# A change to a kernel

A Trainium2 kernel in Tile. Each change is traced through the code before it is run; then its result is given, and at the end why.

## The inputs

From the reference program:

~~~python
D_MODEL = 2048
BATCH = 1
SEQ = 256
DEPTH = 1
DEC_BATCH = 8
DEC_SEQ = 1
PAST_LEN = 2048
PAGE_SIZE = 128
N_MLSTM_HEADS = 4
MLSTM_DK = D_MODEL // 8
MLSTM_DV = D_MODEL // 4
MLSTM_QK = N_MLSTM_HEADS * MLSTM_DK
MLSTM_V = N_MLSTM_HEADS * MLSTM_DV
MLSTM_CHUNK = 64
HEAD_DIM = 64
N_Q_HEADS = D_MODEL // HEAD_DIM
N_KV_HEADS = 4
GROUP = N_Q_HEADS // N_KV_HEADS
ATT_Q = N_Q_HEADS * HEAD_DIM
ATT_KV = N_KV_HEADS * HEAD_DIM
WINDOW = 128
ROT_DIM = HEAD_DIM // 4
ROPE_THETA = 500000.0
D_FF = 11 * D_MODEL // 4
CONV_WIDTH = 3
EPS = 1e-6
D_IN = 2 * MLSTM_QK + 2 * MLSTM_V + 2 * N_MLSTM_HEADS + ATT_Q + 2 * ATT_KV + 2 * D_MODEL
kernel_name = "hybrid_mlstm_swa_sink_convffn_step"
_drawn_inputs = setup_inputs
def setup_inputs(seed: int = 0) -> dict:
    key = jax.random.key(seed)
    ks = jax.random.split(key, 24)
    f32 = jnp.float32
    L = DEPTH
    def nrm(k, shape, s):
        return jax.random.normal(k, shape, f32) * s
    return {
        "x_prompt": nrm(ks[0], (BATCH, SEQ, D_MODEL), 1.0),
        "x_sample": nrm(ks[1], (DEC_BATCH, DEC_SEQ, D_MODEL), 1.0),
        "state_mlstm_c": nrm(ks[2], (L, DEC_BATCH, N_MLSTM_HEADS, MLSTM_DV, MLSTM_DK), 0.1),
        "state_mlstm_n": nrm(ks[3], (L, DEC_BATCH, N_MLSTM_HEADS, MLSTM_DK), 0.1),
        "state_mlstm_m": nrm(ks[4], (L, DEC_BATCH, N_MLSTM_HEADS), 0.5),
        "cache_swa_k": nrm(ks[5], (L, DEC_BATCH, WINDOW, N_KV_HEADS, HEAD_DIM), 1.0),
        "cache_swa_v": nrm(ks[6], (L, DEC_BATCH, WINDOW, N_KV_HEADS, HEAD_DIM), 1.0),
        "state_ffn_conv": nrm(ks[7], (L, DEC_BATCH, CONV_WIDTH - 1, 2 * D_FF), 1.0),
        "g_pre_mix": 1.0 + nrm(ks[8], (L, D_MODEL), 0.05),
        "w_in": nrm(ks[9], (L, D_MODEL, D_IN), D_MODEL ** -0.5),
        "b_if": jnp.concatenate([-1.0 + nrm(ks[10], (L, N_MLSTM_HEADS), 0.1),
                                 3.0 + nrm(ks[11], (L, N_MLSTM_HEADS), 0.1)], axis=-1),
        "attn_sinks": nrm(ks[12], (L, N_Q_HEADS), 0.5),
        "w_branch_a": nrm(ks[13], (L, MLSTM_V, D_MODEL), MLSTM_V ** -0.5),
        "w_branch_b": nrm(ks[14], (L, ATT_Q, D_MODEL), ATT_Q ** -0.5),
        "w_out": nrm(ks[15], (L, D_MODEL, D_MODEL), D_MODEL ** -0.5),
        "g_post_mix": 1.0 + nrm(ks[16], (L, D_MODEL), 0.05),
        "g_pre_ffn": 1.0 + nrm(ks[17], (L, D_MODEL), 0.05),
        "w_up": nrm(ks[18], (L, D_MODEL, 2 * D_FF), D_MODEL ** -0.5),
        "w_conv": nrm(ks[19], (L, CONV_WIDTH, 2 * D_FF), CONV_WIDTH ** -0.5),
        "b_conv": nrm(ks[20], (L, 2 * D_FF), 0.02),
        "w_down": nrm(ks[21], (L, D_FF, D_MODEL), D_FF ** -0.5),
        "g_post_ffn": 1.0 + nrm(ks[22], (L, D_MODEL), 0.05),
    }
def setup_inputs(seed=0):
    import zlib
    import numpy as np
    out = dict(_drawn_inputs(seed))
    spreads = {}
    factors = {'attn_sinks': 4.85, 'b_conv': 3.44}
    for name, (base, spread) in spreads.items():
        noise = np.random.default_rng([zlib.crc32(name.encode()), seed]).standard_normal(out[name].shape)
        drawn = base * np.exp(spread * noise) if base else spread * noise
        out[name] = __import__('jax').numpy.asarray(drawn.astype(out[name].dtype))
    for name, factor in factors.items():
        out[name] = (out[name] * factor).astype(out[name].dtype)
    return out
~~~

## The kernel

This version passes the check below. Parts that the changes do not touch are left out, as marked.

~~~python
from contextlib import ExitStack
import numpy as np
import concourse.bacc as bacc
import concourse.bass as bass
import concourse.tile as tile
from concourse import mybir
from concourse.bass_utils import run_bass_kernel_spmd
F32 = mybir.dt.float32
F32R = mybir.dt.float32r
AF = mybir.ActivationFunctionType
ALU = mybir.AluOpType
AX = mybir.AxisListType
PSUM = bass.MemoryType.PSUM
D = 2048
TP = 256
NB = 8
NT = TP + NB
KT = D // 128
DFF = 5632
FT = DFF // 128
EPS = 1e-6
PAST = 2048
NEG = -1.0e30
C_COS, C_SIN, C_MASK, C_UO, C_MGT, C_NEG3, C_SNK, C_SNKS, C_LEN = 0, 264, 528, 912, 1168, 1296, 1680, 1712, 1714
F_W, F_PAST, F_LEN = 0, 88 * 4, 88 * 4 + 88 * 16
def build(tc, a, o):
    nc = tc.nc
    V, S, G, T = nc.vector, nc.scalar, nc.gpsimd, nc.tensor
    with ExitStack() as ctx:
        wp = ctx.enter_context(tc.tile_pool(name="wp", bufs=3))
        up = ctx.enter_context(tc.tile_pool(name="up", bufs=30))
        cp = ctx.enter_context(tc.tile_pool(name="cp", bufs=4))
        kp = ctx.enter_context(tc.tile_pool(name="kp", bufs=1))
        tp = ctx.enter_context(tc.tile_pool(name="tp", bufs=2))
        pa = ctx.enter_context(tc.tile_pool(name="pa", bufs=4, space=PSUM))
        pm = ctx.enter_context(tc.tile_pool(name="pm", bufs=4, space=PSUM))
        dr = ctx.enter_context(tc.tile_pool(name="dr", bufs=1, space=bass.MemoryType.DRAM))
        def u(dt=F32, shape=(128, 4, NT), nm="u"):
            return up.tile(list(shape), dt, tag="u", name=nm)
        def cslot(shape, nm="cs"):
            return cp.tile(list(shape), F32, tag="c", name=nm)
        def bank(nm="m"):
            return pm.tile([128, 512], F32, tag="m", name=nm)
        def tmp(nm, shape=(128, NT), bufs=2, tag=None, dt=F32):
            return tp.tile(list(shape), dt, tag=tag or nm, name=nm, bufs=bufs)
        running, waiting = [], []
        clock = [0, 0]
        def step():
            clock[0] += 1
            if waiting and clock[0] >= clock[1]:
                gen, gap = waiting.pop(0)
                clock[1] = clock[0] + gap
                running.append(gen)
            for gen in list(running):
                if next(gen, 1):
                    running.remove(gen)
        def launch(gen, gap=0):
            waiting.append((gen, gap))
        def drain():
            while running or waiting:
                clock[1] = 0
                step()
        def product(src, n, xh, xl, K, cuts=None, ahead=None):
            ps = [pa.tile([128, 512], F32, tag="a", name="acc") for _ in range(n)]
            if cuts is None:
                cuts = list(range(0, K, 8 // n)) + [K]
            for k0, k1 in zip(cuts, cuts[1:]):
                kn = k1 - k0
                if ahead:
                    ahead(k0, k1)
                with tc.high_priority(0 if ahead else 4000):
                    raw = wp.tile([128, 8, 128], F32, tag="raw", name="raw")
                    wh = wp.tile([128, 8, 128], F32R, tag="wh", name="wh")
                    wl = wp.tile([128, 8, 128], F32R, tag="wl", name="wl")
                    m = n * kn
                    nc.sync.dma_start(out=raw[:, :m, :].rearrange("p (n k) c -> p n k c", n=n),
                                      in_=src[:, :, k0:k0 + kn, :].rearrange("n p k c -> p n k c"))
                    S.copy(out=wh[:, :m, :], in_=raw[:, :m, :])
                    V.tensor_sub(out=wl[:, :m, :], in0=raw[:, :m, :], in1=wh[:, :m, :].bitcast(F32))
                for i in range(n):
                    for k in range(kn):
                        kt, w = k0 + k, i * kn + k
                        h, l = xh[kt // 4][:, kt % 4, :], xl[kt // 4][:, kt % 4, :]
                        T.matmul(ps[i][:, :NT], wh[:, w, :], h, start=kt == 0, stop=False)
                        T.matmul(ps[i][:, :NT], wh[:, w, :], l, start=False, stop=False)
                        T.matmul(ps[i][:, :NT], wl[:, w, :], h, start=False, stop=kt == K - 1)
                if kn == 8:
                    step()
            return [p[:, :NT] for p in ps]
        def one(src, j, xh, xl, K=KT):
            return product(src[j:j + 1], 1, xh, xl, K)[0]
        def split(hi, lo, src):
            S.copy(out=hi, in_=src)
            V.tensor_sub(out=lo, in0=src, in1=hi.bitcast(F32))
        xh, xl = [u(F32R, nm="xh") for _ in range(4)], [u(F32R, nm="xl") for _ in range(4)]
        xr = [u(nm="xr") for _ in range(4)]
        gv = kp.tile([128, 4, 16], F32, name="gv")
        WT = a["w_in"]
        T_QM, T_KM, T_VM, T_OM, T_QA, T_KA, T_GA, T_GB = 0, 8, 16, 32, 48, 64, 68, 84
        onec = kp.tile([128, 1], F32, name="onec")
        V.memset(onec, 1.0)
        epsc = kp.tile([128, 1], F32, name="epsc")
        V.memset(epsc, EPS)
        warm = tmp("warm", (128, NT), tag="t3", dt=F32R)
        V.memset(warm.bitcast(F32), 0.0)
        S.activation(out=tmp("w1", (128, 1)), in_=onec, func=AF.Sqrt)
        wb = bank("warm")
        for i in range(18):
            T.matmul(wb[:, :NT], warm[:, 0:128], warm, start=i == 0, stop=i == 17)
        def squares(ps, sq, k, n):
            for t, t0 in enumerate((0, 128, NT - 128)):
                T.matmul(ps[:, t:t + 1], sq[:, t0:t0 + 128], onec, start=k == 0 and t == 0, stop=k == n - 1 and t == 2,
                         skip_group_check=True)
        pend = []
        xacc = u(shape=(128, 2, NT), nm="xacc")
        def flush_squares():
            for k0, k1 in pend:
                xc = xr[k0 // 4][:, k0 % 4:k0 % 4 + k1 - k0, :]
                if k1 <= 2:
                    S.activation(out=xacc[:, k0:k1, :], in_=xc, func=AF.Square)
                else:
                    sq = u(shape=(128, 2, NT), nm="sq")
                    S.activation(out=sq, in_=xc, func=AF.Square)
                    V.tensor_add(out=xacc, in0=xacc, in1=sq)
            pend.clear()
        def load_x(k0, k1):
            nc.sync.dma_start(out=xr[k0 // 4][:, k0 % 4:k0 % 4 + k1 - k0, :], in_=a["x"][:, k0:k1, :])
            if k0 == 0:
                nc.sync.dma_start(out=gv, in_=a["g"])
            for k in range(k0, k1):
                xk, gk = xr[k // 4][:, k % 4, :], gv[:, 0, k:k + 1]
                hi, lo = xh[k // 4][:, k % 4, :], xl[k // 4][:, k % 4, :]
                S.activation(out=hi, in_=xk, func=AF.Copy, scale=gk)
                V.scalar_tensor_tensor(out=lo, in0=xk, scalar=gk, in1=hi.bitcast(F32),
                                       op0=ALU.mult, op1=ALU.subtract)
            flush_squares()
            pend.append((k0, k1))
        psk = product(WT[T_KA:T_KA + 4], 4, xh, xl, KT, [0, 1, 2, 4, 6, 8, 10, 12, 14, 16], load_x)
        flush_squares()
        kc = kp.tile([128, 256], F32, name="kc")
        ident, ones = kc[:, 0:128], kc[:, 128:256]
        kt_ = kp.tile([128, C_LEN], F32, tag="kbig", name="katt")
        bif = kp.tile([4, 2], F32, name="bif")
        ms = kp.tile([8, 4], F32, name="ms")
        d8 = kp.tile([8, 8], F32, name="d8")
        nc.sync.dma_start(out=kc, in_=a["kc"])
        nc.sync.dma_start(out=kt_, in_=a["katt"])
        nc.sync.dma_start(out=bif, in_=a["bif"])
        nc.sync.dma_start(out=ms, in_=a["m"])
        nc.sync.dma_start(out=d8, in_=a["d8"])
        cosT, sinT = kt_[:, C_COS:C_COS + NT], kt_[:, C_SIN:C_SIN + NT]
        mask = kt_[:, C_MASK:C_MASK + 384]
        UO = kt_[:, C_UO:C_UO + 256]
        snk, snks = kt_[:, C_SNK:C_SNK + 32], kt_[:, C_SNKS:C_SNKS + 1]
        kr_ = kp.tile([128, 768], F32R, tag="sA", name="kr_")
        Mgt_r, NEG_r, id_r, ones_r = kr_[:, 0:128], kr_[:, 128:512], kr_[:, 512:640], kr_[:, 640:768]
        V.tensor_copy(out=kr_[:, 0:512], in_=kt_[:, C_MGT:C_MGT + 512])
        V.tensor_copy(out=kr_[:, 512:768], in_=kc)
        def rstd_from(sqs, nm):
            with tc.high_priority(5000):
                ps = bank("rs")
                for i, sq in enumerate(sqs):
                    squares(ps, sq, i, len(sqs))
                q = tmp("rq", (128, 16), tag="rq")
                v, r, w = q[:, 0:3], q[:, 3:6], q[:, 6:9]
                S.activation(out=r, in_=ps[:, 0:3], func=AF.Sqrt, scale=1.0 / D, bias=epsc)
                V.tensor_scalar(out=v, in0=ps[:, 0:3], scalar1=1.0 / D, scalar2=EPS, op0=ALU.mult, op1=ALU.add)
                V.reciprocal(out=r, in_=r)
                V.tensor_mul(out=w, in0=r, in1=r)
                V.scalar_tensor_tensor(out=w, in0=w, scalar=-0.5, in1=v, op0=ALU.mult, op1=ALU.mult)
                V.scalar_tensor_tensor(out=r, in0=w, scalar=1.5, in1=r, op0=ALU.add, op1=ALU.mult)
                pb = bank("rb")[:, :NT]
                for t, (c0, c1, i0) in enumerate(((0, 128, 0), (128, 256, 0), (256, NT, 120))):
                    T.matmul(pb[:, c0:c1], r[:, t:t + 1].to_broadcast([128, 128]), ident[:, i0:i0 + c1 - c0],
                             start=True, stop=True)
                if not nm:
                    return pb
                sb = kp.tile([128, NT], F32, tag="rstd", name=nm)
                S.copy(out=sb, in_=pb)
                return sb
        def load_sqrt(src):
            S.activation(out=tmp("w1", (128, 1)), in_=src, func=AF.Sqrt)
        rstd = rstd_from([xacc[:, 0, :], xacc[:, 1, :]], "rstd")
        rot = list(range(8, 16)) + list(range(0, 8)) + list(range(16, 32))
        V.tensor_mul(out=cosT, in0=cosT, in1=rstd)
        V.tensor_mul(out=sinT, in0=sinT, in1=rstd)
        def rope(dst, src):
            kr, sh = tmp("kr", tag="t1"), tmp("sh", tag="t2")
            V.stream_shuffle(out=sh, in_=src, mask=rot)
            V.tensor_mul(out=kr, in0=src, in1=cosT)
            G.tensor_mul(out=sh, in0=sh, in1=sinT)
            G.tensor_add(out=dst, in0=kr, in1=sh)
        KZh, KZl = ([u(F32R, (128, 2, 2, 256), nm) for _ in range(2)] for nm in ("KZh", "KZl"))
        VHL = u(F32R, (128, 2, 4, 128), "VHL")
        kraw, kro = u(nm="kraw"), u(nm="kro")
        kvs = kp.tile([128, 4, NB], F32, name="kvs")
        for f in range(4):
            S.copy(out=kraw[:, f, :], in_=psk[f])
        for f in range(2):
            G.memset(KZh[f].bitcast(F32), 0.0)
            G.memset(KZl[f].bitcast(F32), 0.0)
        for f in range(2):
            rope(kro[:, f, :], kraw[:, f, :])
            for h in range(2):
                src = kro[64 * h:64 * h + 64, f, 0:TP]
                for par in range(2):
                    S.copy(out=KZh[f][64 * par:64 * par + 64, h, par, :], in_=src)
                for par in range(2):
                    V.tensor_sub(out=KZl[f][64 * par:64 * par + 64, h, par, :], in0=src,
                                 in1=KZh[f][64 * h:64 * h + 64, h, h, :].bitcast(F32))
        G.dma_start(out=o["k_new"], in_=kro[:, 0:2, 128:NT])
# ... lines 212 to 219 left out
        G.dma_start(out=o["v_new"], in_=kro[:, 2:4, 128:NT])
        V.tensor_copy(out=kvs, in_=kro[:, :, TP:NT])
# ... lines 222 to 225 left out
        def half(g, q4, Qh, Ql):
            kz = slice(g % 2, g % 2 + 1)
            P1, P0 = cslot((128, 4, 256), "P1"), cslot((128, 4, 128), "P0")
            mx, nb, es, sm = (tmp(n, (128, 4, 2)) for n in ("mx", "nb", "es", "sm"))
            s0 = bank("s0")
            for i in range(2):
# ... lines 232 to 239 left out
                for e in range(2):
                    hq = 2 * i + e
                    V.tensor_tensor_reduce(out=P1[:, hq, :], in0=s1[:, 256 * e:256 * e + 256], in1=mask[:, 0:256],
                                           scale=1.0, scalar=NEG, op0=ALU.add, op1=ALU.max,
                                           accum_out=mx[:, hq, 0:1])
                    V.tensor_tensor_reduce(out=P0[:, hq, :], in0=s0[:, 128 * hq:128 * hq + 128],
                                           in1=mask[:, 256:384], scale=1.0, scalar=NEG, op0=ALU.add, op1=ALU.max,
                                           accum_out=mx[:, hq, 1:2])
            yield
            sk = snk[:, 8 * g + 4 * q4:8 * g + 4 * q4 + 4].unsqueeze(2).to_broadcast([128, 4, 2])
            V.scalar_tensor_tensor(out=mx, in0=mx, scalar=0.125, in1=sk, op0=ALU.mult, op1=ALU.max)
            V.tensor_scalar(out=nb, in0=mx, scalar1=-1.0, scalar2=None, op0=ALU.mult)
            V.tensor_sub(out=es, in0=sk, in1=mx)
            S.activation(out=es, in_=es, func=AF.Exp)
            for hq in range(4):
                S.activation(out=P1[:, hq, :], in_=P1[:, hq, :], func=AF.Exp, scale=0.125,
                             bias=nb[:, hq, 0:1], accum_out=sm[:, hq, 0:1])
                S.activation(out=P0[:, hq, :], in_=P0[:, hq, :], func=AF.Exp, scale=0.125,
                             bias=nb[:, hq, 1:2], accum_out=sm[:, hq, 1:2])
                if hq == 1:
# ... lines 260 to 262 left out
            for hq in range(4):
                V.tensor_scalar(out=P1[:, hq, :], in0=P1[:, hq, :], scalar1=sm[:, hq, 0:1], scalar2=None, op0=ALU.mult)
                V.tensor_scalar(out=P0[:, hq, :], in0=P0[:, hq, :], scalar1=sm[:, hq, 1:2], scalar2=None, op0=ALU.mult)
            yield
            yield
# ... lines 268 to 284 left out
            T.matmul(b0, VHL[:, 0, g, :], PTl[2], start=False, stop=True)
            pv = cslot((128, 4, 256), "pv")
            hf = pv[:, 0:2, :]
            for tb, b in ((1, b1), (0, b0)):
                lo = pv[0:64, 2:4, :].rearrange("p i t -> p (i t)")
                S.copy(out=lo, in_=b[64:128, :])
                for par in range(2):
                    V.tensor_add(out=hf[64 * par:64 * par + 64, :, 128 * tb:128 * tb + 128],
# ... lines 293 to 295 left out
        def sample_attention():
            kTs = [cslot((128, 4, 2, 129), "kT") for _ in range(2)]
            vcs = [cslot((128, 4, 2, 128), "vc") for _ in range(2)]
            for i in range(2):
                G.tensor_copy(out=kTs[i][:, 0, 0, 0:8], in_=kvs[:, 0, :])
# ... lines 301 to 303 left out
                for f in range(2):
                    G.tensor_copy(out=kTs[i][:, :, f, 128:129], in_=kvs[:, f, 4 * i:4 * i + 4].unsqueeze(2))
            yield
            yield
# ... lines 308 to 318 left out
            for i in range(2):
                V.tensor_reduce(out=mx[:, i:i + 1], in_=ss[i][:, 0:129], axis=AX.X, op=ALU.max)
            skb = snks.to_broadcast([128, 2])
            V.scalar_tensor_tensor(out=mx, in0=mx, scalar=0.125, in1=skb, op0=ALU.mult, op1=ALU.max)
            V.tensor_scalar(out=nb, in0=mx, scalar1=-1.0, scalar2=None, op0=ALU.mult)
            V.tensor_sub(out=es, in0=skb, in1=mx)
            S.activation(out=es, in_=es, func=AF.Exp)
            for i in range(2):
                S.activation(out=Ps[:, i, :], in_=ss[i][:, 0:129], func=AF.Exp, scale=0.125, bias=nb[:, i:i + 1],
                             accum_out=sm[:, i:i + 1])
            V.tensor_add(out=sm, in0=sm, in1=es)
            V.reciprocal(out=sm, in_=sm)
            for i in range(2):
                V.tensor_scalar(out=Ps[:, i, :], in0=Ps[:, i, :], scalar1=sm[:, i:i + 1], scalar2=None, op0=ALU.mult)
            yield
            yield
# ... lines 335 to 352 left out
            for j in range(2):
                V.tensor_mul(out=hsv[:, j], in0=bp[:, 0:256].rearrange("p (b h) -> p b h", b=NB),
                             in1=kvs[:, 2 + j, :].unsqueeze(2).to_broadcast([128, NB, 32]))
                V.tensor_add(out=hsv[:, j], in0=hsv[:, j],
                             in1=bv[:, 256 * j:256 * j + 256].rearrange("p (b h) -> p b h", b=NB))
# ... lines 358 to 364 left out
        for g in range(4):
            Qh, Ql = u(F32R, (128, 4, 256), "Qh"), u(F32R, (128, 4, 256), "Ql")
            hf, jt = g % 2, g // 2
            for i in range(4):
                ps = one(WT, T_QA + 4 * g + i, xh, xl)
                qr = tmp("qr", tag="t3")
                rope(qr, ps)
                S.copy(out=Qh[:, i, :], in_=qr[:, 0:TP])
                G.tensor_sub(out=Ql[:, i, :], in0=qr[:, 0:TP], in1=Qh[:, i, :].bitcast(F32))
                for par in range(2):
# ... lines 375 to 381 left out
        R_I, R_LF = gr[0:4, 0, :], gr[0:4, 1, :]
        t0, t1, t2, t3 = (gt[0:4, i, :] for i in range(4))
        rows = kp.tile([128, 4, 256], F32R, tag="sB", name="rows")
        G.memset(rows.bitcast(F32), 0.0)
        V.tensor_mul(out=R_I, in0=ps[0:4, :], in1=rstd[0:4, :])
        V.tensor_scalar(out=R_I, in0=R_I, scalar1=bif[:, 0:1], scalar2=None, op0=ALU.add)
        V.tensor_mul(out=t0, in0=ps[32:36, :], in1=rstd[32:36, :])
        gc = kp.tile([128, 4, 4], F32, name="gc")
        gch = kp.tile([128, 2, 4], F32R, name="gch")
        gcl = kp.tile([128, 2, 4], F32, name="gcl")
        sel = kp.tile([128, 4, 128], F32R, tag="sC", name="sel")
        for h in range(4):
            V.tensor_copy(out=sel[:, h, :], in_=ident[:, h:h + 1].to_broadcast([128, 128]))
        wd = kp.tile([128, 2, 4, 8], F32, name="wd")
        st = kp.tile([8, 4, 4], F32, name="st")
        mnew, wi, dc, em = (st[:, i, :] for i in range(4))
        def gates():
            V.tensor_scalar(out=t0, in0=t0, scalar1=bif[:, 1:2], scalar2=None, op0=ALU.add)
            S.activation(out=t1, in_=t0, func=AF.Abs)
            S.activation(out=t1, in_=t1, func=AF.Exp, scale=-1.0)
            V.tensor_scalar(out=t2, in0=t1, scalar1=1.0, scalar2=None, op0=ALU.add)
            S.activation(out=t3, in_=t2, func=AF.Ln)
            V.scalar_tensor_tensor(out=t1, in0=t2, scalar=-1.0, in1=t1, op0=ALU.add, op1=ALU.subtract)
            V.reciprocal(out=t2, in_=t2)
            V.tensor_mul(out=t1, in0=t1, in1=t2)
            V.tensor_sub(out=t1, in0=t1, in1=t3)
            V.scalar_tensor_tensor(out=R_LF, in0=t0, scalar=0.0, in1=t1, op0=ALU.min, op1=ALU.add)
            yield
            V.tensor_tensor_scan(out=t0[:, 0:TP], data0=R_LF[:, 0:TP], data1=R_I[:, 0:TP], initial=0.0,
                                 op0=ALU.add, op1=ALU.max)
            G.dma_start(out=o["m_p"], in_=t0[:, TP - 1:TP])
            S.activation(out=t1[:, 0:TP], in_=t0[:, 0:TP], func=AF.Exp, scale=-1.0)
            V.tensor_scalar(out=t0[:, 0:TP], in0=t0[:, 0:TP], scalar1=-1.0, scalar2=None, op0=ALU.mult)
            split(rows[0:4, 0, :], rows[0:4, 1, :], t0[:, 0:TP])
            split(rows[0:4, 2, :], rows[0:4, 3, :], t1[:, 0:TP])
# ... lines 417 to 422 left out
            gs = kp.tile([8, 2, 4], F32, name="gs")
# ... lines 424 to 426 left out
            lfm = kp.tile([8, 4], F32, name="lfm")
# ... lines 428 to 431 left out
            V.tensor_sub(out=dc, in0=lfm, in1=mnew)
            V.tensor_scalar(out=em, in0=mnew, scalar1=-1.0, scalar2=None, op0=ALU.mult)
            S.activation(out=st[:, 1:4, :], in_=st[:, 1:4, :], func=AF.Exp)
            dx = kp.tile([8, 2, 4, 8], F32, name="dx")
            for q, row in enumerate((wi, dc)):
                V.tensor_mul(out=dx[:, q], in0=row.unsqueeze(2).to_broadcast([8, 4, 8]),
                             in1=d8.unsqueeze(1).to_broadcast([8, 4, 8]))
            yield
            b = bank("gb8")
            T.matmul(b[:, 0:64], ones[0:8, :], dx.rearrange("p q h b -> p (q h b)"), start=True, stop=True)
            V.tensor_copy(out=wd, in_=b[:, 0:64].rearrange("p (q h b) -> p q h b", q=2, h=4))
        running.append(gates())
        Bp = []
        for c in range(4):
            t = u(nm="Bp")
            for i in range(4):
                ps = one(WT, T_GB + 4 * c + i, xh, xl)
                V.tensor_mul(out=t[:, i, :], in0=ps, in1=rstd)
            Bp.append(t)
        kqd = dr.tile([4, NB, 512], F32, name="kqd")
        ns = up.tile([8, 4, 256], F32, tag="u", name="ns")
        G.dma_start(out=ns, in_=a["n"])
        hmh, hml, wvs = [], [], []
        hS = kp.tile([128, 16, NB], F32, name="hS")
        oS = kp.tile([128, 16, NB], F32, name="oS")
        rds = kp.tile([128, 4, NB], F32, name="rds")
        wv = kp.tile([128, 16, NB], F32, name="wv")
        def qk_products(hd):
            qk = u(nm="qk")
            for i in range(2):
                ps = one(WT, T_QM + 2 * hd + i, xh, xl)
                V.tensor_mul(out=qk[:, i, :], in0=ps, in1=rstd)
            for i in range(2):
                ps = one(WT, T_KM + 2 * hd + i, xh, xl)
                V.scalar_tensor_tensor(out=qk[:, 2 + i, :], in0=ps, scalar=0.0625, in1=rstd,
                                       op0=ALU.mult, op1=ALU.mult)
            return qk
        def decay(hd, qk, box):
# ... lines 470 to 481 left out
            ktk = u(shape=(128, 2, 256), nm="ktk")
            S.copy(out=ktk, in_=b.rearrange("p (t d) -> p t d", t=2))
            wk = u(F32R, (128, 1024), nm="wk")
            Bh, Bl = wk[:, 0:384], wk[:, 384:768]
            for dst, src in ((Bh, gch.bitcast(F32)), (Bl, gcl)):
                V.tensor_scalar(out=dst[:, 0:256], in0=UO, scalar1=src[:, 0, hd:hd + 1], scalar2=None, op0=ALU.mult)
                V.tensor_scalar(out=dst[:, 256:384], in0=UO[:, 0:128], scalar1=src[:, 1, hd:hd + 1], scalar2=None,
                                op0=ALU.mult)
            yield
            Gb, Sb = bank("G"), bank("S")
# ... lines 492 to 502 left out
            for i in range(2):
                T.matmul(Sb[:, 256:384], qk[:, 2 + i, 128:256], qk[:, i, 128:256], start=i == 0, stop=i == 1)
            W = u(shape=(128, 1024), nm="W")
            ST, rden = W[:, 384:768], W[:, 768:1024]
            S.activation(out=W[:, 0:256], in_=Gb[:, 0:256], func=AF.Exp, bias=gc[:, 0, hd:hd + 1])
            S.activation(out=W[:, 256:384], in_=Gb[:, 256:384], func=AF.Exp, bias=gc[:, 1, hd:hd + 1])
            V.tensor_mul(out=ST, in0=W[:, 0:384], in1=Sb[:, 0:384])
            Rh, Rl = u(F32R, (128, 896), "Rh"), u(F32R, (128, 896), "Rl")
            split(Rh[:, 0:256], Rl[:, 0:256], ST[:, 0:256])
            split(Rh[:, 512:640], Rl[:, 512:640], ST[:, 256:384])
            for t, (c0, wc) in enumerate(((256, 255), (640, 383))):
                hi, lo, wc = Rh[:, c0:c0 + 256], Rl[:, c0:c0 + 256], W[:, wc:wc + 1]
                S.activation(out=hi, in_=ktk[:, t, :], func=AF.Copy, scale=wc)
                V.scalar_tensor_tensor(out=lo, in0=ktk[:, t, :], scalar=wc, in1=hi.bitcast(F32),
                                       op0=ALU.mult, op1=ALU.subtract)
            nh = ns[:, hd, :]
            dn = tmp("dn", (8, 12))
            den, dd = dn[:, 0:1], dn[:, 4:12]
            V.tensor_scalar(out=nh, in0=nh, scalar1=dc[:, hd:hd + 1], scalar2=None, op0=ALU.mult)
            V.scalar_tensor_tensor(out=nh, in0=kq8[:, 256:512], scalar=wi[:, hd:hd + 1], in1=nh,
                                   op0=ALU.mult, op1=ALU.add)
            V.tensor_tensor_reduce(out=nj, in0=nh, in1=kq8[:, 0:256], scale=1.0, scalar=0.0, op0=ALU.mult,
                                   op1=ALU.add, accum_out=den)
            S.activation(out=den, in_=den, func=AF.Abs)
            V.tensor_max(out=den, in0=den, in1=em[:, hd:hd + 1])
            V.reciprocal(out=den, in_=den)
            V.tensor_scalar(out=dd, in0=d8, scalar1=den, scalar2=None, op0=ALU.mult)
            yield
            yield
            Db, nb = bank("den"), bank("n")
            for x, r in enumerate((Rh, Rl)):
                T.matmul(Db[:, 0:256], ones_r, r[:, 0:256], start=x == 0, stop=False)
                T.matmul(Db[:, 128:256], ones_r, r[:, 512:640], start=False, stop=x == 1)
            for x in range(2):
                T.matmul(Db[:, 256:512], sel[:, hd, :], rows[:, 2 + x, :], start=x == 0, stop=x == 1)
            for x, r in enumerate((Rh, Rl)):
                for c0 in (256, 640):
                    T.matmul(nb[:, 0:256], ones_r, r[:, c0:c0 + 256], start=x == 0 and c0 == 256,
                             stop=x == 1 and c0 == 640)
            T.matmul(nb[:, 256:264], ones[0:8, :], dd, start=True, stop=True)
            V.tensor_copy(out=rds[:, hd, :], in_=nb[:, 256:264])
            nf = k8[0:1, 768:1024]
            V.tensor_copy(out=nf, in_=nb[0:1, 0:256])
            G.dma_start(out=o["n_p"][hd:hd + 1, :], in_=nf)
            S.activation(out=rden, in_=Db[:, 0:256], func=AF.Abs)
            V.tensor_max(out=rden, in0=rden, in1=Db[:, 256:512])
            V.reciprocal(out=rden, in_=rden)
            box += [Rh, Rl, rden]
        def memory(hd, vT, box):
            vh, vl = u(F32R, (128, 2, 512), "vh"), u(F32R, (128, 2, 512), "vl")
            for t in range(2):
                b = bank("vtk")
                for i in range(4):
                    T.transpose(b[:, 128 * i:128 * i + 128], vT[:, i, 128 * t:128 * t + 128], ident)
                split(vh[:, t, :], vl[:, t, :], b)
            V.tensor_mul(out=wv[:, 4 * hd:4 * hd + 4, :], in0=vT[:, :, TP:NT],
                         in1=wd[:, 0, hd, :].unsqueeze(1).to_broadcast([128, 4, 8]))
            wvs.append(hd)
            yield
            while len(box) < 3:
                yield
            Rh, Rl, rden = box[:3]
            h, cf = u(shape=(128, 4, 256), nm="h"), u(shape=(128, 4, 256), nm="cf")
            yield
            for j in range(4):
                b = bank("nc")
                dv = slice(128 * j, 128 * j + 128)
                for x, (vv, r) in enumerate(((vh, Rh), (vh, Rl), (vl, Rh))):
                    T.matmul(b, vv[:, 0, dv], r[:, 0:512], start=x == 0, stop=False)
                    T.matmul(b[:, 128:512], vv[:, 1, dv], r[:, 512:896], start=False, stop=x == 2)
                V.tensor_mul(out=h[:, j, :], in0=b[:, 0:256], in1=rden)
                S.copy(out=cf[:, j, :], in_=b[:, 256:512])
                yield
            G.dma_start(out=o["c_p"][hd], in_=cf)
            while len(box) < 4:
                yield
            so = box[3]
            V.tensor_mul(out=h, in0=h, in1=so[:, :, 0:TP])
            split(hmh[hd][:, :, 0:TP], hml[hd][:, :, 0:TP], h)
        nums = [kp.tile([128, 4, NB], F32, name=f"num{h}") for h in range(2)]
        def load_state(i):
            hd, bi = divmod(i, NB)
            if bi % 2 == 0:
                kb = cslot((128, 2, 512), "kb")
                G.dma_start(out=kb, in_=kqd[hd, bi:bi + 2, :].partition_broadcast(128))
                kbs.append(kb)
            Ct = cslot((128, 4, 256), "Ct")
            G.dma_start(out=Ct, in_=a["c"][hd, bi])
            cts.append(Ct)
        kbs, cts = [], []
        def states():
            for i in range(4 * NB):
                hd, bi = divmod(i, NB)
                num = nums[hd % 2]
                while len(wvs) <= hd:
                    yield
                if i == 0:
                    load_state(0)
                    for _ in range(3):
                        yield
                if i + 1 < 4 * NB:
                    while len(wvs) <= (i + 1) // NB:
                        yield
                    load_state(i + 1)
                kb, Ct = kbs[i // 2][:, bi % 2, :], cts[i]
                S.activation(out=Ct, in_=Ct, func=AF.Copy, scale=wd[:, 1, hd, bi:bi + 1])
                for j in range(4):
                    V.scalar_tensor_tensor(out=Ct[:, j, :], in0=kb[:, 256:512], scalar=wv[:, 4 * hd + j, bi:bi + 1],
                                           in1=Ct[:, j, :], op0=ALU.mult, op1=ALU.add)
                    cj = tmp("cj", (128, 256), tag="t2")
                    V.tensor_tensor_reduce(out=cj, in0=Ct[:, j, :], in1=kb[:, 0:256], scale=1.0, scalar=0.0,
                                           op0=ALU.mult, op1=ALU.add, accum_out=num[:, j, bi:bi + 1])
                G.dma_start(out=o["c_s"][hd, bi], in_=Ct)
                if bi == NB - 1:
                    V.tensor_mul(out=hS[:, 4 * hd:4 * hd + 4, :], in0=num,
                                 in1=rds[:, hd, :].unsqueeze(1).to_broadcast([128, 4, 8]))
                for _ in range(3):
                    yield
            V.tensor_mul(out=hS, in0=hS, in1=oS)
            for hd in range(4):
                split(hmh[hd][:, :, TP:NT], hml[hd][:, :, TP:NT], hS[:, 4 * hd:4 * hd + 4, :])
        qk = qk_products(0)
        drain()
        for c in range(4):
            S.activation(out=Bp[c], in_=Bp[c], func=AF.Sigmoid)
        boxes = [[] for _ in range(4)]
        running.append(decay(0, qk, boxes[0]))
        for j in range(16):
            ps = one(a["wb"], j, hah, hal)
            V.tensor_mul(out=Bp[j // 4][:, j % 4, :], in0=ps, in1=Bp[j // 4][:, j % 4, :])
        running.append(states())
        for hd in range(4):
            if hd:
                qk = qk_products(hd)
                running.append(decay(hd, qk, boxes[hd]))
            vT = u(nm="vT")
            for i in range(4):
                ps = one(WT, T_VM + 4 * hd + i, xh, xl)
                V.tensor_mul(out=vT[:, i, :], in0=ps, in1=rstd)
            hmh.append(u(F32R, nm="hmh"))
            hml.append(u(F32R, nm="hml"))
            running.append(memory(hd, vT, boxes[hd]))
            so = u(nm="so")
            for i in range(4):
                ps = one(WT, T_OM + 4 * hd + i, xh, xl)
                V.tensor_mul(out=so[:, i, :], in0=ps, in1=rstd)
            S.activation(out=so, in_=so, func=AF.Sigmoid)
            V.tensor_copy(out=oS[:, 4 * hd:4 * hd + 4, :], in_=so[:, :, TP:NT])
            boxes[hd].append(so)
        ga = []
        for c in range(4):
            t = u(nm="ga")
            for i in range(4):
                ps = one(WT, T_GA + 4 * c + i, xh, xl)
                V.tensor_mul(out=t[:, i, :], in0=ps, in1=rstd)
            S.activation(out=t, in_=t, func=AF.Sigmoid)
            ga.append(t)
        drain()
        G.dma_start(out=o["n_s"], in_=ns)
        xs = []
        for c in range(4):
            t = cslot((128, 4, NT), "xs")
            G.dma_start(out=t, in_=a["x"][:, 4 * c:4 * c + 4, :])
            xs.append(t)
        fk = kp.tile([128, F_LEN], F32, tag="kbig", name="fk")
        G.dma_start(out=fk, in_=a["fk"])
        cw = fk[:, 0:352].rearrange("p (f w) -> p f w", w=4)
        past = fk[:, F_PAST:F_LEN].rearrange("p (f b w) -> p f b w", b=NB, w=2)
        pc = kp.tile([128, 88, NB], F32, tag="sA", name="pc")
        up_p = kp.tile([128, 88, 2], F32, tag="sC", name="up_p")
        pc2 = u(shape=(128, 88, NB), nm="pc2")
        G.tensor_mul(out=pc, in0=past[:, :, :, 0], in1=cw[:, :, 0:1].to_broadcast([128, 88, NB]))
        G.tensor_mul(out=pc2, in0=past[:, :, :, 1], in1=cw[:, :, 1:2].to_broadcast([128, 88, NB]))
        G.tensor_add(out=pc, in0=pc, in1=pc2)
        G.tensor_copy(out=past[:, :, :, 0], in_=past[:, :, :, 1])
        mxh, mxl = [], []
        for c in range(4):
            hi, lo = u(F32R, nm="mxh"), u(F32R, nm="mxl")
            for i in range(4):
                ps = one(a["wa"], 4 * c + i, hmh, hml)
                V.tensor_mul(out=ga[c][:, i, :], in0=ps, in1=ga[c][:, i, :])
                V.tensor_add(out=ga[c][:, i, :], in0=ga[c][:, i, :], in1=Bp[c][:, i, :])
                split(hi[:, i, :], lo[:, i, :], ga[c][:, i, :])
            mxh.append(hi)
            mxl.append(lo)
        def normed(w, K, xh, xl, gi, nm):
            acc = tmp("nacc", bufs=1)
            outs, last = [], []
            for j in range(16):
                if j % 4 == 0:
                    t = u(nm=nm)
                    outs.append(t)
                ps = one(w, j, xh, xl, K)
                sq = acc if j == 0 else tmp("nsq", tag="t2", bufs=2)
                with tc.high_priority(5000 if j == 15 else 0):
                    S.activation(out=sq, in_=ps, func=AF.Square)
                if j == 12:
                    load_sqrt(sq[:, 0:1])
                S.activation(out=t[:, j % 4, :], in_=ps, func=AF.Copy, scale=gv[:, gi, j:j + 1])
                if j >= 14:
                    last.append(sq)
                elif j:
                    G.tensor_add(out=acc, in0=acc, in1=sq)
            return outs, rstd_from([acc] + last, None)
        mog, r1 = normed(a["wo"], KT, mxh, mxl, 1, "mog")
        h2h, h2l = [u(F32R, nm="h2h") for _ in range(4)], [u(F32R, nm="h2l") for _ in range(4)]
        acc2 = u(shape=(128, 2, NT), nm="acc2")
        sq2 = [u(shape=(128, 4, NT), nm="sq2") for _ in range(3)]
        r1b = r1.unsqueeze(1).to_broadcast([128, 2, NT])
        with tc.high_priority(5000):
            for k0, k1 in ((0, 1), (1, 2), (2, 4), (4, 6), (6, 8), (8, 10), (10, 12), (12, 14), (14, 16)):
                m, x2 = (t[k0 // 4][:, k0 % 4:k0 % 4 + k1 - k0, :] for t in (mog, xs))
                V.tensor_mul(out=m, in0=m, in1=r1b[:, 0:k1 - k0, :])
                (V if k1 <= 4 else G).tensor_add(out=x2, in0=x2, in1=m)
                for k in range(k0, k1):
                    gk = gv[:, 2, k:k + 1]
                    xk, hi, lo = (t[k // 4][:, k % 4, :] for t in (xs, h2h, h2l))
                    S.activation(out=hi, in_=xk, func=AF.Copy, scale=gk)
                    V.scalar_tensor_tensor(out=lo, in0=xk, scalar=gk, in1=hi.bitcast(F32),
                                           op0=ALU.mult, op1=ALU.subtract)
        for c in range(8):
            x2 = xs[c // 2][:, 2 * (c % 2):2 * (c % 2) + 2, :]
            if c == 0:
                S.activation(out=acc2, in_=x2, func=AF.Square)
            else:
                sq = sq2[(c - 1) // 2 % 3][:, 2 * ((c - 1) % 2):2 * ((c - 1) % 2) + 2, :]
                S.activation(out=sq, in_=x2, func=AF.Square)
                G.tensor_add(out=acc2, in0=acc2, in1=sq)
        yh, yl = [], []
        Eb = kp.tile([128, 4, 2 + NT], F32, tag="sB", name="E")
        E = [Eb[:, i, :] for i in range(4)]
        V.memset(Eb[:, :, 0:2], 0.0)
        def conv(f, ps, e, nm):
            V.tensor_mul(out=e[:, 2:2 + NT], in0=ps, in1=r2)
            return conv2(f, e, nm)
        def conv2(f, e, nm):
            G.tensor_copy(out=up_p[:, f, :], in_=e[:, 256:258])
            G.tensor_copy(out=past[:, f, :, 1], in_=e[:, 258:266])
            c = tmp(nm, tag=nm)
            V.tensor_scalar(out=c, in0=e[:, 2:2 + NT], scalar1=cw[:, f, 2:3], scalar2=cw[:, f, 3:4],
                            op0=ALU.mult, op1=ALU.add)
            V.scalar_tensor_tensor(out=c[:, 0:TP], in0=e[:, 1:1 + TP], scalar=cw[:, f, 1:2], in1=c[:, 0:TP],
                                   op0=ALU.mult, op1=ALU.add)
            V.scalar_tensor_tensor(out=c[:, 0:TP], in0=e[:, 0:TP], scalar=cw[:, f, 0:1], in1=c[:, 0:TP],
                                   op0=ALU.mult, op1=ALU.add)
            V.tensor_add(out=c[:, TP:NT], in0=c[:, TP:NT], in1=pc[:, f, :])
            return c
        r2 = None
        for j in range(FT):
            if j % 4 == 0:
                yh.append(u(F32R, nm="yh"))
                yl.append(u(F32R, nm="yl"))
            if j == 0:
                first = product(a["wu"][0:4], 4, h2h, h2l, KT)
                for e, ps in zip(E, first):
                    S.copy(out=e[:, 2:2 + NT], in_=ps)
                first = [e[:, 2:2 + NT] for e in E]
                r2 = rstd_from([acc2[:, 0, :], acc2[:, 1, :]], "r2")
# ... lines 761 to 771 left out
        G.dma_start(out=o["conv_p"], in_=up_p)
        fo, r3 = normed(a["wdn"], FT, yh, yl, 3, "fog")
        r3b = r3.unsqueeze(1).to_broadcast([128, 2, NT])
        for c in range(8):
            k0 = 2 * (c % 2)
# ... lines 777 to 780 left out
def tiles(w):
    k, n = w.shape
    return np.ascontiguousarray(w.reshape(k // 128, 128, n // 128, 128).transpose(2, 1, 0, 3))
def fold(v):
    return np.ascontiguousarray(v.reshape(v.shape[:-1] + (v.shape[-1] // 128, 128)))
def host_inputs(i):
# ... lines 787 to 789 left out
    A = {}
# ... lines 791 to 814 left out
    inv = (f(500000.0) ** (-np.arange(8, dtype=f) * f(2.0) / f(16))).astype(f)
    ang = pos[None, :] * inv[:, None]
    cos = np.ones((64, NT), f)
    sin = np.zeros((64, NT), f)
    cos[0:8] = cos[8:16] = np.cos(ang)
    sin[0:8], sin[8:16] = -np.sin(ang), np.sin(ang)
    z, n = f(0), f(NEG)
    mask = np.concatenate([np.where(r[None] >= r[:, None], z, n), np.where(r[None] <= r[:, None], z, n),
                           np.where(r[None] <= r[:, None], z, n)], 1)
    U = (r[:, None] <= r[None]).astype(f)
    Mgt = (r[:, None] > r[None]).astype(f)
    negt = np.where(r[:, None] > r[None], n, z)
    sk = i["attn_sinks"][0]
    katt = np.concatenate([np.tile(cos, (2, 1)), np.tile(sin, (2, 1)), mask, U, np.ones((128, 128), f), Mgt, negt,
                           np.zeros((128, 128), f), negt,
                           np.tile(sk[None], (128, 1)), np.tile(sk, 4)[:, None], np.zeros((128, 1), f)], 1)
# ... lines 831 to 835 left out
OUTS = {"y": (128, 16, NT), "c_p": (4, 128, 4, 256), "n_p": (4, 256), "m_p": (4, 1),
# ... lines 837 to 839 left out
def host_outputs(r):
    y = r["y"].transpose(1, 0, 2).reshape(D, NT).T
    yp, ys = y[None, :TP], y[TP:, None]
    cpr = r["c_p"].transpose(0, 2, 1, 3).reshape(1, 1, 4, 512, 256)
    npr = r["n_p"].reshape(1, 1, 4, 256)
    mpr = r["m_p"].reshape(1, 1, 4)
    out = []
    for n in ("k", "v"):
# ... lines 848 to 850 left out
        else:
            smp = np.concatenate([r["v_sh"].reshape(127, NB, 256), t[None, 128:]], 0).transpose(1, 0, 2)
        out.append((t[:128].reshape(1, 1, 128, 4, 64), smp.reshape(1, NB, 128, 4, 64)))
    (kpr, ks), (vpr, vs) = out
# ... lines 855 to 860 left out
def kernel(**inputs):
    arrays = host_inputs({k: np.asarray(v) for k, v in inputs.items()})
    nc = bacc.Bacc("TRN2", target_bir_lowering=False, num_devices=1)
    a = {k: nc.dram_tensor("in_" + k, v.shape, mybir.dt.from_np(v.dtype), kind="ExternalInput").ap()
         for k, v in arrays.items()}
    o = {k: nc.dram_tensor("out_" + k, s, F32, kind="ExternalOutput").ap() for k, s in OUTS.items()}
    with tile.TileContext(nc) as tc:
        build(tc, a, o)
    r = run_bass_kernel_spmd(nc, [{"in_" + k: v for k, v in arrays.items()}], core_ids=[0])
    return host_outputs({k: r.results[0]["out_" + k] for k in OUTS})
~~~

## The check

Each version is built for the chip and then run in the instruction-level simulator with its race detector on. The run must end, and the outputs must be finite and agree with the reference within bounds. A version can fail by a data race, a semaphore race, a deadlock, NaN or inf, wrong values, a read of memory that it has not written, or a refusal by the build. The simulator fills memory that was never written with NaN and refuses most reads of bytes that still belong to an earlier tile. Tile gives a tile its slot at its first write; tiles of one tag take their slots in the order in which the code first writes them, while other ready work may be reordered; a deadlock over slots is found when the kernel is built.

## Change 1, to the kernel above

~~~diff
--- before.py
+++ after.py
@@ -606,9 +606,11 @@
                     load_state(i + 1)
                 kb, Ct = kbs[i // 2][:, bi % 2, :], cts[i]
                 S.activation(out=Ct, in_=Ct, func=AF.Copy, scale=wd[:, 1, hd, bi:bi + 1])
+                ou = cslot((128, 4, 256), "ou")
+                G.tensor_mul(out=ou, in0=kb[:, 256:512].unsqueeze(1).to_broadcast([128, 4, 256]),
+                             in1=wv[:, 4 * hd:4 * hd + 4, bi:bi + 1].to_broadcast([128, 4, 256]))
+                G.tensor_add(out=Ct, in0=Ct, in1=ou)
                 for j in range(4):
-                    V.scalar_tensor_tensor(out=Ct[:, j, :], in0=kb[:, 256:512], scalar=wv[:, 4 * hd + j, bi:bi + 1],
-                                           in1=Ct[:, j, :], op0=ALU.mult, op1=ALU.add)
                     cj = tmp("cj", (128, 256), tag="t2")
                     V.tensor_tensor_reduce(out=cj, in0=Ct[:, j, :], in1=kb[:, 0:256], scale=1.0, scalar=0.0,
                                            op0=ALU.mult, op1=ALU.add, accum_out=num[:, j, bi:bi + 1])
~~~

### Trace

1. The single hunk lies in `states()`.
 - Added: `ou = cslot((128, 4, 256), "ou")`, a third kind of tile in pool `cp`, tag "c", beside `kb` and `Ct`.
 - Added: `G.tensor_mul(out=ou, ...)`, which reads `kb[:, 256:512]` broadcast over four j and `wv[:, 4*hd:4*hd+4, bi:bi+1]` broadcast over 256.
 - Added: `G.tensor_add(out=Ct, in0=Ct, in1=ou)`.
 - Removed: the per-j `V.scalar_tensor_tensor` that wrote `Ct[:, j, :]`. The reduce into `cj` and `num` stays. No PSUM bank or explicit semaphore is touched.

2. Shapes and engine. `kb` is `kbs[i // 2][:, bi % 2, :]`, shape [128, 512]; its second half is [128, 256], unsqueezed to [128, 1, 256] and broadcast to [128, 4, 256]. The `wv` slice is [128, 4, 1], broadcast to [128, 4, 256]. Element (j, d) is kb[256+d] · wv[4hd+j, bi], which is the removed product. All operands are F32 in SBUF. The Trainium skill's GPSIMD page bars that engine from PSUM, and none is used. This closes.

3. Writers before reads. `kb` is written by the `partition_broadcast(128)` DMA in `load_state`. `wv` for head hd is written in `memory` before `wvs.append(hd)`, and `while len(wvs) <= hd: yield` holds the trace until then. `Ct` is loaded by DMA and scaled by `S.activation` before the add. The dependencies cross engines ACT to Pool to DVE, and Tile tracks them through the tile accesses. Values and ordering close.

4. Space. Tag "c" already holds `cslot((128, 4, NT), "xs")`, 4·264·4 = 4224 bytes per partition. `ou` needs 4·256·4 = 4096 bytes, so the slot size does not grow. `cp` has `bufs=4`, so the slot count stays at four.

5. Do four slots suffice? Order of first writes in tag "c" from the start of `states()`:
 - i = 0: `load_state(0)` writes kb0 and Ct0. Then `load_state(1)` has bi = 1, so it writes Ct1 only. Then ou0.
 - i = 1: `load_state(2)` has bi = 2, so it writes kb1 and Ct2. Then ou1.
 - i = 2: `load_state(3)` writes Ct3. Then ou2.
 So the order is kb0, Ct0, Ct1, ou0, kb1, Ct2, ou1, Ct3, ou2.

6. Trip i = 0. kb0, Ct0, Ct1 and ou0 take all four slots, once earlier users have released theirs. ou0 is released after `G.tensor_add`. Ct0 is released after its four reduces and `G.dma_start(out=o["c_s"][hd, bi], in_=Ct)`. kb0 stays live because trip 1 reads `kbs[0][:, 1, :]`; Ct1 stays live because trip 1 processes it.

7. Trip i = 1. kb1 and Ct2 take the two slots left by ou0 and Ct0. The four slots now hold kb0, Ct1, kb1, Ct2. ou1 needs one of them. Can any be released before ou1 is written?
 - kb0: its last readers are ou1's own `G.tensor_mul` and the trip 1 reduces. The reduces read Ct1 after `G.tensor_add(out=Ct, in0=Ct, in1=ou)`, which reads ou1. It cannot be released.
 - Ct1: its add needs ou1, and its store comes after that. It cannot be released.
 - Ct2: its last use is trip 2's store, behind an add that reads ou2. ou2 is first written after ou1 in the same tag. It cannot be released.
 - kb1: it is read by trip 2's ou2 multiply and by trip 3. It cannot be released.

8. Could ou1 take a slot before kb1 or Ct2? `load_state(i + 1)` stands above the `cslot` line for `ou`, and first writes of one tag keep code order. Engine queues and priorities do not change that order. The earlier suspicion therefore stands: ou1 waits on four tiles, each of whose release waits on ou1.

9. Could the previous version hit the same cycle? Without `ou`, trip 1 holds kb0, Ct1, kb1, Ct2: exactly four, and kb0 and Ct1 are released with no further slot. Odd trips were at the limit; the added tile makes five live at once.

10. Later places. A middle trip such as i = 15 crosses into head 1: `load_state(16)` writes a new kb and Ct beside kb7 and Ct15, giving the same demand of five. The last trip, i = 31, loads nothing further and needs three. Left-out lines in `decay`, `half` and `sample_attention` could only hold more slots of this tag and could not free the four in step 7.

11. Weighing. Values, operand legality and initialised reads close. The slot cycle at ou1 in trip i = 1 is formed by code order alone, on every schedule, and is met while the build allocates slots. The forecast is a deadlock over tag "c", found when the kernel is built.

Verdict before the run: it deadlocks (chance of passing: 2 in 100).

### Result

The version deadlocked.

~~~text
DeadlockException: Deadlock detected!
Tile ou_5564 (needed by I-5565, InstTensorTensor from kernel.py::610) is waiting for a slot of tag 'c' of pool 'cp' (bufs=4); all of that tag's slots are held by Ct_5433, Ct_5561, kb_5315, kb_5559.
Tile wh_9846 (needed by I-9849, InstTensorCopy from kernel.py::78) is waiting for a slot of tag 'wh' (without tag= or offset=, a tile's tag is its name) of pool 'wp' (bufs=3); all of that tag's slots are held by wh_9751, wh_9781, wh_9816.
Tile raw_9945 (needed by I-9948, InstDMACopy from kernel.py::76) is waiting for a slot of tag 'raw' (without tag= or offset=, a tile's tag is its name) of pool 'wp' (bufs=3); all of that tag's slots are held by raw_9845, raw_9880, raw_9910.
If the tiles on a line above must be live at the same time, raise bufs= for their tag or give some of them another tag.
  line 869, in kernel: with tile.TileContext(nc) as tc:
~~~

## Trying a fix

Step 7 found this: the holders kb_5315, Ct_5433, kb_5559 and Ct_5561 are its kb0, Ct1, kb1 and Ct2, and ou_5564 is ou1, waiting on all bufs=4. The repair must write ou before the next load claims slots; wh_9846 and raw_9945 likely wait downstream.

~~~diff
--- before.py
+++ after.py
@@ -601,8 +601,4 @@
                     for _ in range(3):
                         yield
-                if i + 1 < 4 * NB:
-                    while len(wvs) <= (i + 1) // NB:
-                        yield
-                    load_state(i + 1)
                 kb, Ct = kbs[i // 2][:, bi % 2, :], cts[i]
                 S.activation(out=Ct, in_=Ct, func=AF.Copy, scale=wd[:, 1, hd, bi:bi + 1])
@@ -611,4 +607,8 @@
                              in1=wv[:, 4 * hd:4 * hd + 4, bi:bi + 1].to_broadcast([128, 4, 256]))
                 G.tensor_add(out=Ct, in0=Ct, in1=ou)
+                if i + 1 < 4 * NB:
+                    while len(wvs) <= (i + 1) // NB:
+                        yield
+                    load_state(i + 1)
                 for j in range(4):
                     cj = tmp("cj", (128, 256), tag="t2")
~~~

The first writes become kb0, Ct0, ou0, Ct1, ou1, kb1, Ct2. In trip 1 kb1 can take Ct0's slot and Ct2 can take ou1's after the add, so four slots suffice and no space is added. The wait on wvs still precedes the reduces and hS, so rds keeps its writer ahead. The remaining risk is a second fault that the deadlock hid. Chance of passing: 90 in 100.

The patched version passed the check.

The run confirms that four slots suffice with the load below the add; the patched version was not run on a chip. The patch cures the cycle and keeps the whole change. It gives up some overlap: in code order the next load follows this trip's multiply and add, and in an odd trip before the last, one of its two tiles needs a slot freed by that trip. The try's "must write `ou` before the next load" is false: a fifth live slot or another tag, space permitting, would also break the cycle.

## Why change 1 failed

The deciding rule is in the check's description: first writes of one tag keep code order. The code supplies the release chain, in which each holder waits directly or indirectly on the tile that lacks a slot. Before the change, `V.scalar_tensor_tensor` updated `Ct[:, j, :]` in place, so trip 1 needed exactly four slots, and `kb0` and `Ct1` could be released without another. Nothing of the failing version reaches a chip, because the build stops.

The trace in hindsight. Steps 5 and 7 decided it: the write order kb1, Ct2, ou1, then the test of each of the four holders. Steps 8 and 9 hold, except that step 9's "Odd trips were at the limit" leaves out i = 31, which loads nothing further and needed two. Recounted for the failing version, step 10's demands stand: five at i = 15, three at i = 31, neither reached by its build. Step 10 is false in "crosses into head 1": with `NB = 8`, trip 15 is the last of head 1, and `load_state(16)` belongs to head 2. The count of five is not affected.

Step 1 is false in "a third kind of tile in pool `cp`": the printed code already puts `P1`, `P0`, `pv`, `kT`, `vc`, `kb`, `Ct` and `xs` there, so `ou` is the ninth by printed names. The slip does not touch the count of live tiles. The cycle uses printed lines alone, and the pass of the patched version shows that left-out lines do not block the new order.

To carry over. When a change adds a temporary to a tag shared with prefetched tiles, list every tile that cannot be released until the temporary is written, including those the prefetch above it has just taken, for odd and even trips, and compare their count plus the temporary with `bufs`.
